# A change to a kernel

A Trainium2 kernel in raw Bass. Each change is traced through the code before it is run; then its result is given, and at the end why.

## The inputs

From the reference program:

~~~python
D_MODEL = 1024
BATCH = 1
SEQ = 256
DEPTH = 2
PLE_DIM = 256
NORM_EPS = 1e-6
MASK_VALUE = -1e30
SWA_Q_HEADS = 8
SWA_KV_HEADS = 2
SWA_HEAD_DIM = 64
SWA_WINDOW = 128
ROT_DIM = SWA_HEAD_DIM // 4
ROPE_THETA = 500000.0
GLA_HEADS = 4
GLA_DK = 64
GLA_DV = 128
GLA_GATE_RANK = 16
GLA_GATE_NORM = 16.0
GLA_CHUNK = 64
GDN_HEADS = 4
GDN_DK = 128
GDN_DV = 128
GDN_CONV = 4
GDN_CHUNK = 64
N_BRANCH = 3
N_GROUPS = 4
EXPERTS_PER_GROUP = 8
N_EXPERTS = N_GROUPS * EXPERTS_PER_GROUP
EXPERT_FF = 512
TOP_K = 2
MOE_BLOCK = 128
SWA_Q = SWA_Q_HEADS * SWA_HEAD_DIM
SWA_KV = SWA_KV_HEADS * SWA_HEAD_DIM
GLA_K = GLA_HEADS * GLA_DK
GLA_V = GLA_HEADS * GLA_DV
GDN_K = GDN_HEADS * GDN_DK
GDN_V = GDN_HEADS * GDN_DV
GDN_QKV = 2 * GDN_K + GDN_V
IN_SPLITS = (SWA_Q, SWA_KV, SWA_KV,
             GLA_K, GLA_K, GLA_V, GLA_GATE_RANK, GLA_V,
             GDN_QKV, GDN_HEADS, GDN_HEADS, GDN_V,
             N_BRANCH * D_MODEL)
IN_DIM = sum(IN_SPLITS)
~~~

The reference program's inputs, by name, type and shape:

~~~text
x: float32 [1, 256, 1024]
p: float32 [2, 1, 256, 256]
positions: int32 [1, 256]
attn_norm: float32 [2, 1024]
w_in: float32 [2, 1024, 7448]
q_norm: float32 [2, 64]
k_norm: float32 [2, 64]
sinks: float32 [2, 8]
gla_wa2: float32 [2, 16, 256]
gla_ba: float32 [2, 256]
gla_norm: float32 [2, 128]
gdn_conv: float32 [2, 4, 1536]
gdn_a_log: float32 [2, 4]
gdn_dt_bias: float32 [2, 4]
gdn_norm: float32 [2, 128]
w_br_a: float32 [2, 512, 1024]
w_br_b: float32 [2, 512, 1024]
w_br_c: float32 [2, 512, 1024]
w_o: float32 [2, 1024, 1024]
ffn_norm: float32 [2, 1024]
w_coarse: float32 [2, 1024, 4]
b_coarse: float32 [2, 4]
w_fine: float32 [2, 1024, 32]
b_fine: float32 [2, 32]
w_gate_e: float32 [2, 32, 1024, 512]
w_up_e: float32 [2, 32, 1024, 512]
w_down_e: float32 [2, 32, 512, 1024]
ple_norm: float32 [2, 1024]
w_ple_gate: float32 [2, 1024, 1024]
w_ple: float32 [2, 256, 1024]
~~~

## The kernel

This version passes the check below. Parts that the changes do not touch are left out, as marked.

~~~python
from contextlib import ExitStack
import numpy as np
import concourse.bass as bass
from concourse import mybir
F32 = mybir.dt.float32
I32 = mybir.dt.int32
ALU = mybir.AluOpType
ACT = mybir.ActivationFunctionType
AX = mybir.AxisListType
P = 128
D = 1024
SEQ = 256
T = SEQ // P
KT = D // P
EPS = 1e-6
BIG = 1e30
HEADS_A, KV_A, HD_A = 8, 2, 64
QK_A = (HEADS_A + KV_A) * HD_A
ROT = HD_A // 4
HALF = ROT // 2
H = 4
DK_B = 64
CHUNK = 64
RANK = 16
E = 32
GROUPS = 4
PER_GROUP = E // GROUPS
PAIRS = E // 2
FF = 512
FT = FF // P
CAP = 64
ROUNDS_MAX = 32
ROUNDS_LIMIT = PAIRS + 2 * SEQ // (CAP + 1)
PLE = 256
SLOT = 8 * 520
C_AQ, C_AK, C_BQ, C_BK, C_BV, C_LR, C_BR = 0, 512, 768, 1024, 1280, 1792, 1808
C_CQKV, C_BETA, C_CG, C_GATE = 2320, 3856, 3864, 4376
STATIC = [
# ... lines 39 to 48 left out
 J_GA0, J_WA, J_GA1, J_WO0, J_WO1, J_ROUTER, J_PG0, J_PG1, J_PLE) = range(24)
BEFORE_MOE = J_ROUTER + 1
NS = len(STATIC)
# ... lines 52 to 54 left out
LEVELS = 6
def _tables():
    t = {}
    t["ident"] = _s == _c
    t["causal"] = (_s <= _c) & _same
    t["after"] = (_s > _c) & _same
    t["chunk0"] = np.broadcast_to(_s < CHUNK, (P, P))
    t["chunk1"] = np.broadcast_to(_s >= CHUNK, (P, P))
    t["not_causal_big"] = np.where((_s <= _c) & _same, 0.0, BIG)
    for l in range(LEVELS):
        b = 1 << l
        t[f"level{l}"] = (_s // (2 * b) == _c // (2 * b)) & (_s // b % 2 == 0) & (_c // b % 2 == 1)
    t["ones"] = np.ones((P, P))
    t["before"] = _s < _c
    t["swa0"] = np.where(_c <= _s, 0.0, -BIG)
    k = np.arange(2 * P)[None, :]
    t["swa1"] = np.where((k > _s) & (k <= _s + P), 0.0, -BIG)
    t["pair_diag"] = (_s // DK_B) == (k // P)
    t["iota64"] = np.broadcast_to(np.arange(CAP), (P, CAP))
    t["iota32"] = np.broadcast_to(np.arange(ROUNDS_MAX), (P, ROUNDS_MAX))
    t["desc32"] = np.broadcast_to(E - np.arange(E), (P, E))
    t["desc4"] = np.broadcast_to(GROUPS - np.arange(GROUPS), (P, GROUPS))
    inv = (1.0 / (np.float32(500000.0) ** (np.arange(0, ROT, 2, dtype=np.float32) / np.float32(ROT))))
    t["inv_freq"] = np.broadcast_to(inv.astype(np.float32), (P, HALF))
    t["eps"] = np.full((P, 1), EPS)
    t["eps4"] = np.full((P, 1), 4 * EPS)
    t["one"] = np.ones((P, 1))
    at, off, parts = {}, 0, []
    for name, a in t.items():
        at[name] = (off, a.shape[1])
        off += a.shape[1]
        parts.append(np.asarray(a, np.float32))
    return at, np.concatenate(parts, 1)
TABLE_AT, TABLES = _tables()
ROWS = {"qk_gain": QK_A, "gla_norm": 128, "gdn_norm": 128, "sinks": HEADS_A, "dt_bias": H, "a_log": H,
        "b_router": 36}
ROW_AT, _o = {}, 0
for _n, _w in ROWS.items():
    ROW_AT[_n] = (_o, _w)
    _o += _w
ROW_N = _o
COLS = {"attn_norm": KT, "ffn_norm": KT, "ple_norm": KT, "conv": 48}
# ... lines 97 to 100 left out
COL_N = _o
class Signal:
    def __init__(self, sem, per):
        self.sem, self.per = sem, per
    def at(self, layer, k):
        return layer * self.per + k
def build(nc, a):
    with ExitStack() as ctx:
        _build(nc, a, ctx)
def _build(nc, a, ctx):
    L_N = a["x_layers"]
    def sb(name, shape, dt=F32):
        return ctx.enter_context(nc.sbuf_tensor(name, shape, dt))
    def signal(name, per=1):
        return Signal(ctx.enter_context(nc.semaphore(name)), per)
    ring = sb("ring", [P, 6, SLOT])
    tab = sb("tab", [P, TABLES.shape[1]])
# ... lines 118 to 125 left out
    posi = sb("posi", [P, T], I32)
    small = sb("small", [P, 512])
    big_a = sb("big_a", [P, 14848])
    ps = ctx.enter_context(nc.psum_tensor("ps", [P, 8, 512], F32))
    class Arena:
        def __init__(self, ap):
            self.ap, self.off, self.size = ap, 0, ap.shape[1]
        def take(self, *dims, at=None):
            n = int(np.prod(dims))
            off = self.off if at is None else at
            if at is None:
                self.off += n
            assert off + n <= self.size, (off + n, self.size)
            v = self.ap[:, off:off + n]
            if len(dims) == 2:
                return v.rearrange("p (a b) -> p a b", a=dims[0])
            if len(dims) == 3:
                return v.rearrange("p (a b c) -> p a b c", a=dims[0], b=dims[1])
            return v
    A = Arena(big_a[:, :])
    scratch = Arena(ring[:, 3:6, :].rearrange("p s n -> p (s n)"))
    def table(name):
        o, n = TABLE_AT[name]
        return tab[:, o:o + n]
    def row(name):
        o, n = ROW_AT[name]
        return rows[:, o:o + n]
    def col(name):
        o, n = COL_AT[name]
        return cols[:, o:o + n]
    ident = table("ident")
    causal, after = table("causal"), table("after")
# ... lines 158 to 169 left out
    kg = scratch.take(T, 512)
    kd = scratch.take(T, 512)
    decT = scratch.take(T, 4, P)
    AT = scratch.take(T, 4, P)
    lower = scratch.take(T, 4, P)
    X = scratch.take(T, 4, P)
    XT = scratch.take(T, 4, P)
    Pm = scratch.take(T, 4, P)
    attG = scratch.take(T, 4, P)
    vnew = scratch.take(T, 512)
# ... lines 180 to 186 left out
    def in_h(i):
        return h_flat[:, 512 * i:512 * (i + 1)].rearrange("p (t n) -> p t n", t=T)
# ... lines 189 to 204 left out
    M = Arena(big_a[:, :])
# ... lines 206 to 237 left out
    def sm(*dims):
        n = int(np.prod(dims))
        v = small[:, so[0]:so[0] + n]
        so[0] += n
        assert so[0] <= 512
        if len(dims) == 2:
            return v.rearrange("p (a b) -> p a b", a=dims[0])
        if len(dims) == 3:
            return v.rearrange("p (a b c) -> p a b c", a=dims[0], b=dims[1])
        return v
# ... lines 248 to 252 left out
    beta = sm(T, H)
# ... lines 254 to 256 left out
    expG = sm(T, 4, H)
    negG = sm(T, H)
    betaG = sm(T, H)
# ... lines 260 to 263 left out
    den = sm(T, HEADS_A)
    esink = sm(T, HEADS_A)
    ra = [sm(T, 10, HALF) for _ in range(1)][0]
    so2 = sb("rope_tmp", [P, 3, T, 10, HALF])
    sso = sm(T, H)
    gmx = sm(T)
    m1 = sm(T)
# ... lines 271 to 275 left out
    pk = sm(T)
    s_tab = signal("tables_loaded")
    s_x0 = signal("x_loaded")
    s_par = signal("params_loaded", 3)
    s_par_used = signal("params_used")
    s_pin = signal("ple_input_loaded")
    s_slot = [signal(f"slot{i}_loaded") for i in range(6)]
    s_static_used = signal("static_chunk_used", NS)
# ... lines 284 to 309 left out
    s_trc_p = signal("c_transposed", 4)
    s_trc = signal("c_transposed_taken", 4)
    s_qd = signal("q_decayed")
# ... lines 313 to 322 left out
    s_wu_p = signal("w_u_products", T)
    s_wu = signal("w_u_ready", T)
    s_ws = signal("w_state", 3)
    s_vn = signal("v_new_ready", 4)
# ... lines 327 to 337 left out
    s_mg = signal("merge_added", 12)
# ... lines 339 to 363 left out
    s_mT = signal("merged_taken", 4)
# ... lines 365 to 395 left out
    def plan(eng, L, at, lo, hi):
        return eng.value_load(tbl[0:1, bass.ds(L * 64 + at, 1)], min_val=lo, max_val=hi)
    block = ctx.enter_context(nc.Block())
    def slot_view(j):
        name, c0, n = STATIC[j]
        kt = {"w_br_a": 4, "w_br_b": 4, "w_br_c": 4, "w_ple": 2}.get(name, KT)
        return ring[:, j % 3, 0:kt * n].rearrange("p (k n) -> p k n", k=kt)
    def chunk_used(L, j):
        return L * NS + 3 + j + 1
    def slot_loaded(L, j):
        return 16 * (L * (NS // 3 + PAIRS) + j // 3 + 1 + (PAIRS if j >= BEFORE_MOE else 0))
    def pair_loaded(L, c, pair):
        if c < 3:
            return 16 * (L * (NS // 3 + PAIRS) + BEFORE_MOE // 3 + pair + 1)
        return 16 * (L * PAIRS + pair + 1)
    @block.sync
    def _(sp):
        sp.dma_start(tab[:, :], a["tables"]).then_inc(s_tab.sem, 16)
        sp.dma_start(posi[:, :], a["positions"].rearrange("(t p) -> p t", p=P),
                     allow_slow_non_contiguous=True).then_inc(s_tab.sem, 16)
        sp.dma_start(x[:, :, :], a["x"].rearrange("(t p) d -> p t d", p=P)).then_inc(s_x0.sem, 16)
        moe = {"w_gate_e": a["w_gate_e"].rearrange("l e (p k) n -> (l e) p (k n)", k=KT),
               "w_up_e": a["w_up_e"].rearrange("l e (p k) n -> (l e) p (k n)", k=KT),
               "w_down_e": a["w_down_e"].rearrange("l e (p k) n -> (l e) p (k n)", k=FT)}
        def one(ap, i):
            return ap[bass.ds(i, 1)]
        with sp.Fori(0, L_N) as L:
            sp.wait_ge(s_par_used.sem, s_par_used.at(L, 1))
            sp.dma_start(cols[:, :], one(a["cols"], L).rearrange("l p n -> (l p) n")).then_inc(s_par.sem, 16)
            sp.dma_start(rows[:, :], one(a["rows"], L).rearrange("l n -> (l n)").partition_broadcast(P)
                         ).then_inc(s_par.sem, 16)
            sp.dma_start(wa2[:, :], one(a["wa2"], L).rearrange("l k n -> (l k) n")).then_inc(s_par.sem, 16)
            def load_static(j):
                name, c0, n = STATIC[j]
                kt = slot_view(j).shape[1]
                src = one(a[name], L)[:, :, c0:c0 + n].rearrange("l (p k) n -> (l p) k n", k=kt)
                sp.dma_start(slot_view(j), src).then_inc(s_slot[j % 3].sem, 16)
            for j in range(BEFORE_MOE):
                if j != J_AQ:
                    sp.wait_ge(s_static_used.sem, chunk_used(L, j - 2 if j == J_BK else j - 3))
                load_static(j)
            def load_pair(i, c):
                name = ("w_gate_e", "w_up_e", "w_down_e")[c // 2]
                src = one(moe[name], L * E + 2 * i + c % 2).rearrange("l p n -> (l p) n")
                sp.dma_start(ring[:, c, 0:4096], src).then_inc(s_slot[c].sem, 16)
            for c in range(3):
                sp.wait_ge(s_static_used.sem, chunk_used(L, BEFORE_MOE + c - 3))
                load_pair(0, c)
            sp.wait_ge(s_mT.sem, s_mT.at(L, 4))
            for c in range(3, 6):
                load_pair(0, c)
            sp.wait_ge(s_tbl.sem, L + 1)
            total = plan(sp, L, ROUNDS_MAX + PAIRS - 1, 1, 4096)
            with sp.Fori(1, PAIRS) as i:
                done = plan(sp, L, ROUNDS_MAX - 1 + i, 1, 4096)
                for s, c in ((s_gate, 0), (s_gate, 1), (s_up, 2), (s_up, 3), (s_down, 4), (s_down, 5)):
                    if c % 2 == 0:
                        sp.wait_ge(s.sem, done)
                    load_pair(i, c)
            sp.wait_ge(s_gate.sem, total)
            load_static(J_PG0)
            load_static(J_PG1)
            sp.wait_ge(s_up.sem, total)
            load_static(J_PLE)
        for t in range(T):
            sp.wait_ge(s_pg.sem, 4 * L_N + (3 if t == 0 else 4))
            sp.dma_start(a["out"].rearrange("(t p) d -> p t d", p=P)[:, t, :], x[:, t, :]).then_inc(s_out.sem, 16)
        sp.wait_ge(s_out.sem, 16 * T)
    @block.gpsimd
    def _(pool):
        pool.memset(blrT[:, :], 1.0).then_inc(s_zero.sem, 1)
        with pool.Fori(0, L_N) as L:
            for l in range(LEVELS):
                for t in range(T):
                    if l == 0:
                        pool.wait_ge(s_A.sem, s_A.at(L, t + 1))
                    else:
                        pool.wait_ge(s_P_p.sem, s_P_p.at(L, 2 * (l - 1) + t + 1))
                    pool.tensor_tensor(lower[:, t], AT[:, t],
                                       table(f"level{l}").unsqueeze(1).broadcast_to([P, 4, P]),
                                       ALU.mult).then_inc(s_lv.sem, 1)
            pool.wait_ge(s_wo.sem, s_wo.at(L, 1))
            pool.dma_start(pin, a["p"][bass.ds(L, 1)].rearrange("l (t p) n -> p (l t) n", p=P)
                           ).then_inc(s_pin.sem, 16)
            pool.memset(ye, 0.0)
            pool.memset(selwT, 0.0).then_inc(s_init.sem, 1)
    @block.tensor
    def _(pe):
        mm = nc.tensor.matmul
        tr = nc.tensor.transpose
        for c in range(3):
            pe.sem_inc(s_static_used.sem, 1)
        pe.sem_inc(s_swT_p.sem, 1)
        pe.wait_ge(s_tab.sem, 32)
        with pe.Fori(0, L_N) as L:
            def transpose_h(n):
                for t in range(T):
                    pe.wait_ge(s_h.sem, s_h.at(L, n * T + t + 1))
                    for q in range(2):
                        for k in range(4):
                            last = tr(ps[:, 4 + 2 * t + q, k * P:(k + 1) * P], h[:, t, 4 * q + k:D:KT], ident)
                        last.then_inc(s_hTp.sem, 1)
            def token_major(j, t, bank, c0, n, at=0):
                w = slot_view(j)
                for k in range(w.shape[1]):
                    last = mm(ps[:, bank, at:at + n], hT[:, k, t * P:(t + 1) * P], w[:, k, c0:c0 + n],
                              start=(k == 0), stop=(k == w.shape[1] - 1))
                return last
            def need(j):
                pe.wait_ge(s_slot[j % 3].sem, slot_loaded(L, j))
            transpose_h(0)
            pe.wait_ge(s_hT.sem, s_hT.at(L, 4))
            def channel_group(g):
                need(J_CQ + g)
                w = slot_view(J_CQ + g)
                if g == 2:
                    pe.wait_ge(s_conv_y.sem, s_conv_y.at(L, 1))
                for m in range(4):
                    b = (0 if g % 2 == 0 else 6) + m // 2
                    for k in range(KT):
                        last = mm(ps[:, b, (m % 2) * SEQ:(m % 2 + 1) * SEQ], w[:, k, m * P:(m + 1) * P],
                                  hT[:, k, :], start=(k == 0), stop=(k == KT - 1))
                last.then_inc(s_static_used.sem, 1)
            def conv_transposes(g):
                pe.wait_ge(s_conv_s.sem, s_conv_s.at(L, g + 1))
                if g:
                    pe.wait_ge(s_ct.sem, s_ct.at(L, g))
                for t in range(T):
                    for m in range(4):
                        last = tr(ps[:, 2 + t, m * P:(m + 1) * P], conv_y[:, m, t * P:(t + 1) * P], ident)
                last.then_inc(s_ct_p.sem, 1)
# ... lines 527 to 564 left out
            def c_transposes(i, src, b, ready):
                ready()
                for t in range(T):
                    for hh in range(H):
                        last = tr(ps[:, b + t, hh * P:(hh + 1) * P], src[:, t, hh * P:(hh + 1) * P], ident)
                last.then_inc(s_trc_p.sem, 1)
            def k_ready():
                pe.wait_ge(s_kqn.sem, L + 1)
                pe.wait_ge(s_pj_act.sem, s_pj_act.at(L, 1))
                pe.wait_ge(s_G.sem, s_G.at(L, 2))
# ... lines 575 to 580 left out
            def kb_ready():
                pe.wait_ge(s_kb.sem, L + 1)
                pe.wait_ge(s_pj_dve.sem, s_pj_dve.at(L, 2))
            c_transposes(1, tmpk, 4, kb_ready)
            def q_ready():
                pe.wait_ge(s_trc.sem, s_trc.at(L, 1))
# ... lines 587 to 600 left out
            def qd_ready():
                pe.wait_ge(s_qd.sem, L + 1)
            c_transposes(3, ct[:, :, 0:512], 6, qd_ready)
            units = [(J_BK, 0), (J_BK, 1), (J_AQ, 0), (J_AQ, 1)]
            def unit(i):
                j, t = units[i]
                if t == 0:
                    need(j)
                    pe.wait_ge(s_pj_act.sem, s_pj_act.at(L, 2 + i // 2))
                last = token_major(j, t, t, 0, 512)
                if t == 1:
                    last.then_inc(s_static_used.sem, 1)
# ... lines 613 to 644 left out
            for t in range(T):
# ... lines 646 to 649 left out
                for hh in range(H):
                    last = mm(ps[:, 4 + t, hh * P:(hh + 1) * P], XT[:, t, hh, :],
                              ct[:, t, 1024 + hh * P:1024 + (hh + 1) * P], start=True, stop=True)
                last.then_inc(s_wu_p.sem, 1)
            def scan(n):
                t, r = n // 2, CHUNK * (n % 2)
                if n:
                    pe.wait_ge(s_S.sem, s_S.at(L, n))
                    m = CHUNK if r == 0 else P
                    for hh in range(H):
                        last = mm(ps[0:m, 6, hh * P:(hh + 1) * P], wT[:, hh, t * P:t * P + m], Sc[:, hh, :],
                                  start=True, stop=True)
                    last.then_inc(s_ws.sem, 1)
                if n == 0:
                    pe.wait_ge(s_wu.sem, s_wu.at(L, 2))
                if n:
                    for hh in range(H):
                        mm(ps[r:r + CHUNK, 2 + t, hh * P:(hh + 1) * P], qdT_c[:, hh, t * P + r:t * P + r + CHUNK],
                           Sc[:, hh, :], start=(hh == 0), stop=(hh == H - 1), skip_group_check=True)
                pe.wait_ge(s_vn.sem, s_vn.at(L, n + 1))
                if n < 3:
                    for hh in range(H):
                        last = mm(ps[:, 7, hh * P:(hh + 1) * P], kd[r:r + CHUNK, t, hh * P:(hh + 1) * P],
                                  vnew[r:r + CHUNK, t, hh * P:(hh + 1) * P], start=True, stop=True)
                    last.then_inc(s_ds.sem, 1)
                if r:
                    for half in range(2):
                        o = CHUNK * half
                        for hh in range(H):
                            last = mm(ps[o:o + CHUNK, 2 + t, hh * P:(hh + 1) * P], attG[:, t, hh, o:o + CHUNK],
                                      vnew[:, t, hh * P:(hh + 1) * P],
                                      start=(t == 0 and half == 0 and hh == 0), stop=(hh == H - 1), skip_group_check=True)
                    last.then_inc(s_oc.sem, 1)
            def gla_state_product(n):
                t, r = n // 2, CHUNK * (n % 2)
                b = 1 - n % 2
                if n == 2:
                    pe.wait_ge(s_Sb.sem, s_Sb.at(L, 1))
                for g in range(2):
                    last = mm(ps[:, b, g * 256:(g + 1) * 256], kdb[r:r + CHUNK, t, g * P:(g + 1) * P],
                              bt[r:r + CHUNK, t, 512 + g * 256:512 + (g + 1) * 256], start=True, stop=True)
                last.then_inc(s_du_p.sem, 1)
            scan(0)
            pe.wait_ge(s_lar.sem, L + 1)
            for t in range(T):
                mm(ps[:, 0, t * 256:(t + 1) * 256], causal, la[:, t, :], start=True, stop=True)
            for t in range(T):
# ... lines 697 to 725 left out
            for t in range(T):
# ... lines 727 to 740 left out
                last.then_inc(s_oc.sem, 1)
            def y_transposes(n):
                pe.wait_ge(s_y.sem, s_y.at(L, n + 1))
                for t in range(T):
                    for k in range(4):
                        last = tr(ps[:, 6 + t, k * P:(k + 1) * P], y_of[n][:, t, k:512:4], ident)
                last.then_inc(s_yT_p.sem, 1)
            def merge_gates(n, jg):
                need(jg)
                for t in range(T):
                    if n:
                        pe.wait_ge(s_mg.sem, s_mg.at(L, 4 * n + t - 1))
                    last = token_major(jg, t, t, 0, 512)
                last.then_inc(s_static_used.sem, 1)
            def branch_product(t, f, jg):
                w = slot_view(jg + 1)
                for k in range(4):
                    last = mm(ps[:, 2 + t, :], yT[:, k, t * P:(t + 1) * P], w[:, k, f * 512:(f + 1) * 512],
                              start=(k == 0), stop=(k == 3))
                return last
            def merge_first(n, jg):
                need(jg + 1)
                pe.wait_ge(s_yT.sem, s_yT.at(L, n + 1))
                for t in range(T):
                    branch_product(t, 0, jg).then_inc(s_gt_p.sem, 1)
            def merge_second(n, jg):
                need(jg + 2)
                pe.wait_ge(s_mg.sem, s_mg.at(L, 4 * n + 1))
                token_major(jg + 2, 0, 0, 0, 512)
                branch_product(0, 1, jg).then_inc(s_gt_p.sem, 1)
                pe.wait_ge(s_mg.sem, s_mg.at(L, 4 * n + 2))
                branch_product(1, 1, jg).then_inc(s_static_used.sem, 1)
                token_major(jg + 2, 1, 1, 0, 512).then_inc(s_static_used.sem, 1)
            merge_gates(0, J_GC0)
            y_transposes(0)
            merge_first(0, J_GC0)
            merge_second(0, J_GC0)
# ... lines 778 to 782 left out
                tr(ps[:, 6, t * P:(t + 1) * P], aq[:, t, 512:640], ident)
                last = tr(ps[:, 6, 256 + t * P:256 + (t + 1) * P], kswap[:, t, :], ident)
            last.then_inc(s_tra_p.sem, 1)
            merge_gates(1, J_GB0)
            def score(hh, t, out):
                r = HD_A * (hh % 2)
                kv = hh // (HEADS_A // KV_A)
                keys = (kTa if kv == hh % 2 else kTb)[r:r + HD_A, 0:P * (t + 1)]
                return mm(out, qT_a[r:r + HD_A, hh // 2, t * P:(t + 1) * P], keys, start=True, stop=True)
            pe.wait_ge(s_tra.sem, L + 1)
            for hh in range(HEADS_A):
                last = score(hh, 0, ps[:, 4 + hh % 2, (hh // 2) * P:(hh // 2 + 1) * P])
            last.then_inc(s_sc_p.sem, 1)
            y_transposes(1)
            merge_first(1, J_GB0)
            pe.wait_ge(s_sc.sem, s_sc.at(L, 1))
            for hh in range(HEADS_A):
                b = (6, 4)[hh % 2] + hh // 4
                last = score(hh, 1, ps[:, b, (hh // 2 % 2) * SEQ:(hh // 2 % 2 + 1) * SEQ])
            last.then_inc(s_sc_p.sem, 1)
            merge_second(1, J_GB0)
            merge_gates(2, J_GA0)
            pe.wait_ge(s_pe.sem, L + 1)
            for i in range(6):
                if i >= 4:
# ... lines 808 to 818 left out
                                  start=(kb == 0), stop=(kb == t))
                last.then_inc(s_pv.sem, 1)
            y_transposes(2)
            merge_first(2, J_GA0)
            merge_second(2, J_GA0)
            pe.wait_ge(s_mg.sem, s_mg.at(L, 12))
            for t in range(T):
                for q in range(2):
                    for k in range(4):
                        last = tr(ps[:, 4 + 2 * t + q, k * P:(k + 1) * P], merged[:, t, 4 * q + k:D:KT], ident)
                    last.then_inc(s_mT_p.sem, 1)
            pe.wait_ge(s_mT.sem, s_mT.at(L, 4))
            for f in range(2):
                need(J_WO0 + f)
                for t in range(T):
                    token_major(J_WO0 + f, t, 2 * f + t, 0, 512).then_inc((s_wo, s_static_used)[t].sem, 1)
            transpose_h(1)
            pe.wait_ge(s_hT.sem, s_hT.at(L, 8))
            need(J_ROUTER)
            for t in range(T):
                last = token_major(J_ROUTER, t, 6, 0, 36, at=64 * t)
            last.then_inc(s_static_used.sem, 1)
            pe.wait_ge(s_init.sem, L + 1)
            for t in range(T):
# ... lines 843 to 849 left out
            mm(ps[:, 7, 2 * E:3 * E], table("ones"), chosen[:, 0, :], start=True, stop=False)
            mm(ps[:, 7, 2 * E:3 * E], table("ones"), chosen[:, 1, :], start=False, stop=True).then_inc(s_pos_p.sem, 1)
            def gather():
                for k in range(KT):
                    for t in range(T):
                        last = mm(ps[:, 4 + k // 4, (k % 4) * P:(k % 4 + 1) * P], h[:, t, k:D:KT],
                                  sel[:, t].rearrange("p j s -> p (j s)"), start=(t == 0), stop=(t == T - 1))
                last.then_inc(s_ga.sem, 1)
            def scatter():
                for t in range(T):
                    for f in range(2):
                        last = mm(ps[:, 2 * t + f, :], selwT[:, t * P:(t + 1) * P], ye[:, f * 512:(f + 1) * 512],
                                  start=False, stop=False, skip_group_check=True)
                return last
# ... lines 864 to 919 left out
            for f in range(2):
                need(J_PG0 + f)
                for t in range(T):
# ... lines 923 to 927 left out
                    if t == 1:
                        last.then_inc(s_static_used.sem, 1)
                    for k in range(2):
                        last = mm(ps[:, b + 1, :], pinT[:, k, t * P:(t + 1) * P], w[:, k, f * 512:(f + 1) * 512],
                                  start=(k == 0), stop=(k == 1))
                    last.then_inc((s_pg_p if i < 3 else s_static_used).sem, 1)
    @block.scalar
    def _(act):
        def fn(*args, **kw):
            return nc.scalar.activation(*args, **kw)
        eps, one = table("eps"), table("one")
        def table_of(function):
            fn(warm[:, 0:1], one, function)
        act.wait_ge(s_trig.sem, 1)
        fn(cossin[:, :, :, :], cossin[:, :, :, :], ACT.Sin).then_inc(s_trigd.sem, 1)
        act.sem_inc(s_swT.sem, 1)
        act.sem_inc(s_hg.sem, 1)
        act.sem_inc(s_ye.sem, 1)
        act.wait_ge(s_x0.sem, 16)
        with act.Fori(0, L_N) as L:
            def rms_of_x(n):
                for t in range(T):
                    if n == 0:
                        act.wait_ge(s_pg.sem, 4 * L + 3 + t)
                    else:
                        act.wait_ge(s_x.sem, s_x.at(L, (n - 1) * T + t + 1))
                    fn(h[:, t, :], x[:, t, :], ACT.Square, accum_out=ss[:, t:t + 1])
                    act.drain()
                    fn(rms[:, t:t + 1], ss[:, t:t + 1], ACT.Sqrt, scale=1.0 / D, bias=eps).then_inc(s_ss.sem, 1)
            rms_of_x(0)
            table_of(ACT.Tanh)
            act.wait_ge(s_par.sem, 48 * (L + 1))
            fn(nea, row("a_log"), ACT.Exp)
            for g in range(3):
                act.wait_ge(s_conv_y.sem, s_conv_y.at(L, g + 1))
                fn(conv_e, conv_y, ACT.Tanh, scale=0.5).then_inc(s_conv_e.sem, 1)
                if g == 2:
                    act.wait_ge(s_static_used.sem, chunk_used(L, J_CG))
                    fn(ba.rearrange("p t n -> p (t n)"), ps[:, 6, 0:16], ACT.Copy).then_inc(s_beta_e.sem, 1)
                    fn(cg, ps[:, 4:6, :], ACT.Tanh, scale=0.5).then_inc(s_gexp.sem, 1)
# ... lines 968 to 970 left out
                fn(ct[:, :, g * 512:(g + 1) * 512], ps[:, 2:4, :], ACT.Copy, scale=0.5
                   ).then_inc(s_ct.sem, 1)
            act.wait_ge(s_static_used.sem, chunk_used(L, J_BVT))
            act.wait_ge(s_zero.sem, 1)
            fn(blrT[0:RANK, :], ps[0:RANK, 7, 0:SEQ], ACT.Copy)
# ... lines 976 to 980 left out
            act.wait_ge(s_nsq.sem, L + 1)
            fn(ssq, ssq, ACT.Sqrt, bias=eps).then_inc(s_nr.sem, 1)
            act.wait_ge(s_G_p.sem, L + 1)
            fn(expG.rearrange("p t a h -> p (t a h)"), ps[:, 6, 64:96], ACT.Exp).then_inc(s_G.sem, 1)
            fn(negG, ps[:, 6, 64:96].rearrange("p (t a) -> p t a", t=T)[:, :, 0:4], ACT.Copy, scale=-1.0
               ).then_inc(s_G.sem, 1)
            act.wait_ge(s_static_used.sem, chunk_used(L, J_BR))
            fn(br, ps[:, 4:6, :], ACT.Tanh, scale=0.5).then_inc(s_gexp.sem, 1)
            def take_c(i, dst, b):
                act.wait_ge(s_trc_p.sem, s_trc_p.at(L, i + 1))
                for t in range(T):
                    last = fn(dst[:, :, t * P:(t + 1) * P], ps[:, b + t, :].rearrange("p (h n) -> p h n", h=H),
                              ACT.Copy)
                last.then_inc(s_trc.sem, 1)
            take_c(0, kT_c, 6)
            act.drain()
            for t in range(T):
                act.wait_ge(s_dm.sem, s_dm.at(L, t + 1))
                for hh in range(H):
                    last = fn(decT[:, t, hh, :], decT[:, t, hh, :], ACT.Exp, bias=negG[:, t, hh:hh + 1])
                last.then_inc(s_dec.sem, 1)
            act.wait_ge(s_static_used.sem, chunk_used(L, J_AKV))
            fn(aq[:, :, 512:768], ps[:, 0:2, 0:256], ACT.Copy)
            fn(bt[:, :, 0:256], ps[:, 0:2, 256:512], ACT.Copy).then_inc(s_pj_act.sem, 1)
# ... lines 1005 to 1007 left out
            for l in range(LEVELS):
# ... lines 1009 to 1013 left out
                if l in (1, 3):
                    act.wait_ge(s_static_used.sem, chunk_used(L, J_BK + l // 2))
                    if l == 1:
                        last = fn(bt[:, :, 256:768], ps[:, 0:2, :], ACT.Copy)
# ... lines 1018 to 1024 left out
            for t in range(T):
                act.wait_ge(s_wu_p.sem, s_wu_p.at(L, t + 1))
                act.wait_ge(s_trc.sem, s_trc.at(L, 4))
                fn(wT[:, :, t * P:(t + 1) * P], ps[:, 2 + t, :].rearrange("p (h n) -> p h n", h=H), ACT.Copy)
                fn(u[:, t, :], ps[:, 4 + t, :], ACT.Copy).then_inc(s_wu.sem, 1)
            act.wait_ge(s_b_p.sem, L + 1)
            fn(eb.rearrange("p t n -> p (t n)"), ps[:, 0, :], ACT.Exp)
            fn(enb.rearrange("p t n -> p (t n)"), ps[:, 0, :], ACT.Exp, scale=-1.0)
# ... lines 1033 to 1037 left out
            def o_norm(n):
                act.wait_ge(s_on.sem, s_on.at(L, n + 1))
                fn(sso, sso, ACT.Sqrt, scale=4.0 / P, bias=table("eps4")).then_inc(s_onr.sem, 1)
            table_of(ACT.Sqrt)
            o_norm(0)
            o_norm(1)
            act.wait_ge(s_asq.sem, L + 1)
            fn(ssa, ssa, ACT.Sqrt, scale=1.0 / HD_A, bias=eps).then_inc(s_ar.sem, 1)
            def take_yT(n):
                act.wait_ge(s_yT_p.sem, s_yT_p.at(L, n + 1))
                for t in range(T):
                    last = fn(yT[:, :, t * P:(t + 1) * P], ps[:, 6 + t, :].rearrange("p (k n) -> p k n", k=4), ACT.Copy)
                last.then_inc(s_yT.sem, 1)
            def gate(i):
                if i % 4 < 3:
                    act.wait_ge(s_gt_p.sem, s_gt_p.at(L, 3 * (i // 4) + i % 4 + 1))
                else:
                    act.wait_ge(s_static_used.sem, chunk_used(L, J_GC1 + 3 * (i // 4)))
                if i >= 2:
                    act.wait_ge(s_mg.sem, s_mg.at(L, i - 1))
                fn(tmpA[:, i % 2, :], ps[:, i % 2, :], ACT.Tanh, scale=0.5).then_inc(s_gt_e.sem, 1)
            table_of(ACT.Tanh)
# ... lines 1060 to 1117 left out
            for i in range(4):
                if i < 3:
                    act.wait_ge(s_pg_p.sem, s_pg_p.at(L, i + 1))
                else:
                    act.wait_ge(s_static_used.sem, chunk_used(L, J_PLE))
                fn(gtmp[:, i % 2, :], ps[:, 2 * (i % 2), :], ACT.Tanh, scale=0.5).then_inc(s_pg_e.sem, 1)
            table_of(ACT.Sqrt)
    @block.vector
    def _(dve):
        v = nc.vector
        tt, ts, stt = v.tensor_tensor, v.tensor_scalar, v.scalar_tensor_tensor
        def over(ap, shape):
            return ap.broadcast_to(shape)
        dve.sem_inc(s_par_used.sem, 1)
        for _i in range(4):
            dve.sem_inc(s_pg.sem, 1)
        dve.wait_ge(s_tab.sem, 32)
        trig = so2[:, :, :, :, :].rearrange("p a t h n -> p (a t h n)")
        n_trig = 2 * T * HALF
        posf, kf2, ang2 = trig[:, 0:T], trig[:, 16:16 + n_trig], trig[:, 64:64 + n_trig]
        kf = kf2.rearrange("p (w t n) -> p w t n", w=2, t=T)
        ang = ang2.rearrange("p (w t n) -> p w t n", w=2, t=T)
        v.tensor_copy(posf, posi[:, :])
        dve.drain()
        for w in range(2):
            tt(ang[:, w], over(posf.unsqueeze(2), [P, T, HALF]), over(table("inv_freq").unsqueeze(1), [P, T, HALF]),
               ALU.mult)
        dve.drain()
        for w in range(2):
# ... lines 1147 to 1160 left out
        dve.drain()
        ts(cossin[:, :, :, :], ang, 3.1415925, -3.1415925, ALU.min, ALU.max).then_inc(s_trig.sem, 1)
        v.memset(base_f[:, :], 0.0)
        dve.wait_ge(s_x0.sem, 16)
        dve.wait_ge(s_trigd.sem, 1)
        with dve.Fori(0, L_N) as L:
            def normed(n, t):
                dve.wait_ge(s_ss.sem, s_ss.at(L, n * T + t + 1))
                v.reciprocal(rstd[:, t:t + 1], rms[:, t:t + 1])
                dve.drain()
                ts(h[:, t, :], x[:, t, :], rstd[:, t:t + 1], None, ALU.mult).then_inc(s_h.sem, 1)
            def take_hT(n, gain):
                if n == 0:
                    dve.wait_ge(s_par.sem, 48 * (L + 1))
                for q in range(4):
                    t, half = divmod(q, 2)
                    dve.wait_ge(s_hTp.sem, s_hTp.at(L, 4 * n + q + 1))
                    tt(hT[:, 4 * half:4 * half + 4, t * P:(t + 1) * P],
                       ps[:, 4 + q, :].rearrange("p (k n) -> p k n", k=4),
                       over(col(gain)[:, 4 * half:4 * half + 4].unsqueeze(2), [P, 4, P]), ALU.mult
                       ).then_inc(s_hT.sem, 1)
            def twice_gated(out, half_tanh, gated):
                return stt(out=out, in0=half_tanh, scalar=1.0, in1=gated, op0=ALU.add, op1=ALU.mult)
# ... lines 1184 to 1187 left out
            def conv(g):
                b = 0 if g % 2 == 0 else 6
                dve.wait_ge(s_static_used.sem, chunk_used(L, J_CQ + g))
                if g:
                    dve.wait_ge(s_ct_p.sem, s_ct_p.at(L, g))
# ... lines 1193 to 1224 left out
            def heads(ap):
                return ap.rearrange("p t (h n) -> p t h n", n=P)
# ... lines 1227 to 1239 left out
            qc, kc, vc = ct[:, :, 0:512], ct[:, :, 512:1024], ct[:, :, 1024:1536]
            def by_head(out, in0, scale, **kw):
                return tt(heads(out), heads(in0), over(scale.unsqueeze(3), [P, T, H, P]), ALU.mult)
            by_head(kc, kc, ssq[:, :, 4:8])
            by_head(qc, qc, ssq[:, :, 0:4]).then_inc(s_kqn.sem, 1)
            dve.drain()
            by_head(tmpk, kc, beta).then_inc(s_kb.sem, 1)
            by_head(vc, vc, beta)
            dve.wait_ge(s_gexp.sem, s_gexp.at(L, 2))
            twice_gated(br, br, ps[:, 4:6, :]).then_inc(s_pj_dve.sem, 1)
            dve.wait_ge(s_G.sem, s_G.at(L, 2))
            tt(betaG, beta, expG[:, :, 0, :], ALU.mult)
            dve.drain()
            by_head(kg, kc, betaG)
            by_head(kd, kc, expG[:, :, 1, :])
            for t in range(T):
                dve.wait_ge(s_Gr_p.sem, s_Gr_p.at(L, t + 1))
                tt(decT[:, t], ps[:, 2 + t, :].rearrange("p (h n) -> p h n", h=H),
                   over(table("not_causal_big").unsqueeze(1), [P, 4, P]), ALU.subtract).then_inc(s_dm.sem, 1)
            for t in range(T):
                dve.wait_ge(s_dec.sem, s_dec.at(L, t + 1))
                dve.wait_ge(s_A_p.sem, s_A_p.at(L, t + 1))
                tt(AT[:, t], ps[:, 2 + t, :].rearrange("p (h n) -> p h n", h=H), decT[:, t], ALU.mult
                   ).then_inc(s_A.sem, 1)
            for t in range(T):
                dve.wait_ge(s_at_p.sem, s_at_p.at(L, t + 1))
                tt(attG[:, t], ps[:, 4 + t, :].rearrange("p (h n) -> p h n", h=H), decT[:, t], ALU.mult
                   ).then_inc(s_at.sem, 1)
            dve.wait_ge(s_trc_p.sem, s_trc_p.at(L, 3))
            by_head(qc, qc, expG[:, :, 0, :]).then_inc(s_qd.sem, 1)
            for l in range(LEVELS):
                for t in range(T):
                    dve.wait_ge(s_D_p.sem, s_D_p.at(L, 2 * l + t + 1))
# ... lines 1273 to 1276 left out
                    tt(XT[:, t], XT[:, t] if l else idb, ps[:, 4 + t, :].rearrange("p (h n) -> p h n", h=H),
                       ALU.subtract).then_inc(s_X.sem, 1)
                dve.drain()
            def scan_v(n):
                t, r = n // 2, CHUNK * (n % 2)
                rs = slice(r, r + CHUNK)
                if n == 0:
                    dve.wait_ge(s_wu.sem, s_wu.at(L, 2))
                    v.tensor_copy(vnew[rs, t, :], u[rs, t, :]).then_inc(s_vn.sem, 1)
                else:
                    dve.wait_ge(s_ws.sem, s_ws.at(L, n))
                    tt(vnew[rs, t, :], u[rs, t, :], ps[rs, 6, :], ALU.subtract).then_inc(s_vn.sem, 1)
            def scan_S(n):
                t = n // 2
                dve.wait_ge(s_ds.sem, s_ds.at(L, n + 1))
                new = ps[:, 7, :].rearrange("p (h n) -> p h n", h=H)
                if n == 0:
                    v.tensor_copy(Sc, new).then_inc(s_S.sem, 1)
                else:
                    tt(Sc, Sc, over(expG[:, t, 2 + n % 2, :].unsqueeze(2), [P, H, P]), ALU.mult)
                    dve.drain()
                    tt(Sc, Sc, new, ALU.add).then_inc(s_S.sem, 1)
                dve.drain()
# ... lines 1300 to 1357 left out
            def merge(i):
                f, t = (i % 4) // 2, i % 2
                e = tmpA[:, t, :]
                dve.wait_ge(s_gt_e.sem, s_gt_e.at(L, i + 1))
                dst = merged[:, t, f * 512:(f + 1) * 512]
                if i < 4:
                    twice_gated(dst, e, ps[:, 2 + t, :]).then_inc(s_mg.sem, 1)
                else:
                    twice_gated(e, e, ps[:, 2 + t, :])
                    dve.drain()
                    tt(dst, dst, e, ALU.add).then_inc(s_mg.sem, 1)
# ... lines 1369 to 1462 left out
            def first_max(dst, vals, top, desc):
                for t in range(T):
                    stt(out=dst[:, t, :], in0=vals[:, t, :], scalar=top[:, t:t + 1], in1=desc, op0=ALU.is_equal,
                        op1=ALU.mult)
                dve.drain()
                v.tensor_reduce(pk, dst, AX.X, ALU.max)
                dve.drain()
                tt(dst, dst, over(pk.unsqueeze(2), [P, T, E]), ALU.is_equal)
                dve.drain()
# ... lines 1472 to 1503 left out
            def select(dst, pair, offset):
                for t in range(T):
                    last = stt(out=dst[:, t], in0=over(posm[:, t, bass.ds(pair * 2, 2)].unsqueeze(2), [P, 2, CAP]),
                               scalar=offset, in1=over(table("iota64").unsqueeze(1), [P, 2, CAP]),
                               op0=ALU.subtract, op1=ALU.is_equal)
                return last
# ... lines 1510 to 1548 left out
            def take_gathered():
                for half in range(2):
                    last = tt(xgT[:, 4 * half:4 * half + 4, :], ps[:, 4 + half, :].rearrange("p (k n) -> p k n", k=4),
                              over(col("ffn_norm")[:, 4 * half:4 * half + 4].unsqueeze(2), [P, 4, P]), ALU.mult)
                last.then_inc(s_xg.sem, 1)
# ... lines 1554 to 1605 left out
def kernel(**inputs):
# ... lines 1607 to 1609 left out
    L = i["w_in"].shape[0]
    def by_feature(g):
        return g.reshape(L, P, -1)
    conv = i["gdn_conv"].transpose(0, 2, 1).reshape(L, 12, P, 4).transpose(0, 2, 1, 3).reshape(L, P, 48)
    arrays = {
# ... lines 1615 to 1620 left out
        "rows": np.concatenate([np.tile(i["q_norm"], (1, HEADS_A)), np.tile(i["k_norm"], (1, KV_A)), i["gla_norm"],
# ... lines 1622 to 1632 left out
    for name, v in arrays.items():
        v = np.ascontiguousarray(v)
        feed[f"in_{name}"] = v
        a[name] = nc.dram_tensor(f"in_{name}", v.shape, mybir.dt.from_np(v.dtype), kind="ExternalInput").ap()
    a["out"] = nc.dram_tensor("out_x", (SEQ, D), F32, kind="ExternalOutput").ap()
# ... lines 1638 to 1641 left out
~~~

## The check

Each version is built for the chip and then run in the instruction-level simulator with its race detector on. The run must end, and the outputs must be finite and agree with the reference within bounds. A version can fail by a data race, a semaphore race, a deadlock, NaN or inf, wrong values, a read of memory that it has not written, or a refusal by the build. The simulator fills memory that was never written with NaN and refuses most reads of bytes that still belong to an earlier tile.

## Change 1, to the kernel above

~~~diff
--- before.py
+++ after.py
@@ -74,8 +74,6 @@
     t["iota32"] = np.broadcast_to(np.arange(ROUNDS_MAX), (P, ROUNDS_MAX))
     t["desc32"] = np.broadcast_to(E - np.arange(E), (P, E))
     t["desc4"] = np.broadcast_to(GROUPS - np.arange(GROUPS), (P, GROUPS))
-    inv = (1.0 / (np.float32(500000.0) ** (np.arange(0, ROT, 2, dtype=np.float32) / np.float32(ROT))))
-    t["inv_freq"] = np.broadcast_to(inv.astype(np.float32), (P, HALF))
     t["eps"] = np.full((P, 1), EPS)
     t["eps4"] = np.full((P, 1), 4 * EPS)
     t["one"] = np.ones((P, 1))
@@ -86,6 +84,7 @@
         parts.append(np.asarray(a, np.float32))
     return at, np.concatenate(parts, 1)
 TABLE_AT, TABLES = _tables()
+INV_FREQ = (1.0 / (np.float32(500000.0) ** (np.arange(0, ROT, 2, dtype=np.float32) / np.float32(ROT)))).astype(np.float32)
 ROWS = {"qk_gain": QK_A, "gla_norm": 128, "gdn_norm": 128, "sinks": HEADS_A, "dt_bias": H, "a_log": H,
         "b_router": 36}
 ROW_AT, _o = {}, 0
@@ -264,6 +263,7 @@
     den = sm(T, HEADS_A)
     esink = sm(T, HEADS_A)
     ra = [sm(T, 10, HALF) for _ in range(1)][0]
+    inv_freq = sb("inv_freq", [P, HALF])
     so2 = sb("rope_tmp", [P, 3, T, 10, HALF])
     sso = sm(T, H)
     gmx = sm(T)
@@ -276,6 +276,7 @@
     pk = sm(T)
     s_tab = signal("tables_loaded")
     s_x0 = signal("x_loaded")
+    s_posi = signal("positions_loaded")
     s_par = signal("params_loaded", 3)
     s_par_used = signal("params_used")
     s_pin = signal("ple_input_loaded")
@@ -410,10 +411,10 @@
         return 16 * (L * PAIRS + pair + 1)
     @block.sync
     def _(sp):
+        sp.dma_start(posi[:, :], a["positions"].rearrange("(t p) -> p t", p=P),
+                     allow_slow_non_contiguous=True).then_inc(s_posi.sem, 16)
+        sp.dma_start(x[:, :, :], a["x"].rearrange("(t p) d -> p t d", p=P)).then_inc(s_x0.sem, 16)
         sp.dma_start(tab[:, :], a["tables"]).then_inc(s_tab.sem, 16)
-        sp.dma_start(posi[:, :], a["positions"].rearrange("(t p) -> p t", p=P),
-                     allow_slow_non_contiguous=True).then_inc(s_tab.sem, 16)
-        sp.dma_start(x[:, :, :], a["x"].rearrange("(t p) d -> p t d", p=P)).then_inc(s_x0.sem, 16)
         moe = {"w_gate_e": a["w_gate_e"].rearrange("l e (p k) n -> (l e) p (k n)", k=KT),
                "w_up_e": a["w_up_e"].rearrange("l e (p k) n -> (l e) p (k n)", k=KT),
                "w_down_e": a["w_down_e"].rearrange("l e (p k) n -> (l e) p (k n)", k=FT)}
@@ -486,7 +487,7 @@
         for c in range(3):
             pe.sem_inc(s_static_used.sem, 1)
         pe.sem_inc(s_swT_p.sem, 1)
-        pe.wait_ge(s_tab.sem, 32)
+        pe.wait_ge(s_tab.sem, 16)
         with pe.Fori(0, L_N) as L:
             def transpose_h(n):
                 for t in range(T):
@@ -660,8 +661,6 @@
                         last = mm(ps[0:m, 6, hh * P:(hh + 1) * P], wT[:, hh, t * P:t * P + m], Sc[:, hh, :],
                                   start=True, stop=True)
                     last.then_inc(s_ws.sem, 1)
-                if n == 0:
-                    pe.wait_ge(s_wu.sem, s_wu.at(L, 2))
                 if n:
                     for hh in range(H):
                         mm(ps[r:r + CHUNK, 2 + t, hh * P:(hh + 1) * P], qdT_c[:, hh, t * P + r:t * P + r + CHUNK],
@@ -690,6 +689,7 @@
                               bt[r:r + CHUNK, t, 512 + g * 256:512 + (g + 1) * 256], start=True, stop=True)
                 last.then_inc(s_du_p.sem, 1)
             scan(0)
+            pe.wait_ge(s_wu.sem, s_wu.at(L, 2))
             pe.wait_ge(s_lar.sem, L + 1)
             for t in range(T):
                 mm(ps[:, 0, t * 256:(t + 1) * 256], causal, la[:, t, :], start=True, stop=True)
@@ -745,13 +745,14 @@
                     for k in range(4):
                         last = tr(ps[:, 6 + t, k * P:(k + 1) * P], y_of[n][:, t, k:512:4], ident)
                 last.then_inc(s_yT_p.sem, 1)
-            def merge_gates(n, jg):
-                need(jg)
-                for t in range(T):
-                    if n:
-                        pe.wait_ge(s_mg.sem, s_mg.at(L, 4 * n + t - 1))
-                    last = token_major(jg, t, t, 0, 512)
-                last.then_inc(s_static_used.sem, 1)
+            def merge_gate(n, jg, t):
+                if t == 0:
+                    need(jg)
+                if n:
+                    pe.wait_ge(s_mg.sem, s_mg.at(L, 4 * n + t - 1))
+                last = token_major(jg, t, t, 0, 512)
+                if t == T - 1:
+                    last.then_inc(s_static_used.sem, 1)
             def branch_product(t, f, jg):
                 w = slot_view(jg + 1)
                 for k in range(4):
@@ -771,7 +772,8 @@
                 pe.wait_ge(s_mg.sem, s_mg.at(L, 4 * n + 2))
                 branch_product(1, 1, jg).then_inc(s_static_used.sem, 1)
                 token_major(jg + 2, 1, 1, 0, 512).then_inc(s_static_used.sem, 1)
-            merge_gates(0, J_GC0)
+            merge_gate(0, J_GC0, 0)
+            merge_gate(0, J_GC0, 1)
             y_transposes(0)
             merge_first(0, J_GC0)
             merge_second(0, J_GC0)
@@ -783,17 +785,18 @@
                 tr(ps[:, 6, t * P:(t + 1) * P], aq[:, t, 512:640], ident)
                 last = tr(ps[:, 6, 256 + t * P:256 + (t + 1) * P], kswap[:, t, :], ident)
             last.then_inc(s_tra_p.sem, 1)
-            merge_gates(1, J_GB0)
+            merge_gate(1, J_GB0, 0)
+            merge_gate(1, J_GB0, 1)
             def score(hh, t, out):
                 r = HD_A * (hh % 2)
                 kv = hh // (HEADS_A // KV_A)
                 keys = (kTa if kv == hh % 2 else kTb)[r:r + HD_A, 0:P * (t + 1)]
                 return mm(out, qT_a[r:r + HD_A, hh // 2, t * P:(t + 1) * P], keys, start=True, stop=True)
             pe.wait_ge(s_tra.sem, L + 1)
+            y_transposes(1)
             for hh in range(HEADS_A):
                 last = score(hh, 0, ps[:, 4 + hh % 2, (hh // 2) * P:(hh // 2 + 1) * P])
             last.then_inc(s_sc_p.sem, 1)
-            y_transposes(1)
             merge_first(1, J_GB0)
             pe.wait_ge(s_sc.sem, s_sc.at(L, 1))
             for hh in range(HEADS_A):
@@ -801,7 +804,7 @@
                 last = score(hh, 1, ps[:, b, (hh // 2 % 2) * SEQ:(hh // 2 % 2 + 1) * SEQ])
             last.then_inc(s_sc_p.sem, 1)
             merge_second(1, J_GB0)
-            merge_gates(2, J_GA0)
+            merge_gate(2, J_GA0, 0)
             pe.wait_ge(s_pe.sem, L + 1)
             for i in range(6):
                 if i >= 4:
@@ -819,18 +822,20 @@
                                   start=(kb == 0), stop=(kb == t))
                 last.then_inc(s_pv.sem, 1)
             y_transposes(2)
+            merge_gate(2, J_GA0, 1)
             merge_first(2, J_GA0)
             merge_second(2, J_GA0)
-            pe.wait_ge(s_mg.sem, s_mg.at(L, 12))
-            for t in range(T):
+            for t in range(T):
+                pe.wait_ge(s_mg.sem, s_mg.at(L, 11 + t))
                 for q in range(2):
                     for k in range(4):
                         last = tr(ps[:, 4 + 2 * t + q, k * P:(k + 1) * P], merged[:, t, 4 * q + k:D:KT], ident)
                     last.then_inc(s_mT_p.sem, 1)
-            pe.wait_ge(s_mT.sem, s_mT.at(L, 4))
             for f in range(2):
                 need(J_WO0 + f)
                 for t in range(T):
+                    if f == 0:
+                        pe.wait_ge(s_mT.sem, s_mT.at(L, 2 * t + 2))
                     token_major(J_WO0 + f, t, 2 * f + t, 0, 512).then_inc((s_wo, s_static_used)[t].sem, 1)
             transpose_h(1)
             pe.wait_ge(s_hT.sem, s_hT.at(L, 8))
@@ -954,6 +959,7 @@
                     fn(h[:, t, :], x[:, t, :], ACT.Square, accum_out=ss[:, t:t + 1])
                     act.drain()
                     fn(rms[:, t:t + 1], ss[:, t:t + 1], ACT.Sqrt, scale=1.0 / D, bias=eps).then_inc(s_ss.sem, 1)
+            table_of(ACT.Sqrt)
             rms_of_x(0)
             table_of(ACT.Tanh)
             act.wait_ge(s_par.sem, 48 * (L + 1))
@@ -1121,7 +1127,6 @@
                 else:
                     act.wait_ge(s_static_used.sem, chunk_used(L, J_PLE))
                 fn(gtmp[:, i % 2, :], ps[:, 2 * (i % 2), :], ACT.Tanh, scale=0.5).then_inc(s_pg_e.sem, 1)
-            table_of(ACT.Sqrt)
     @block.vector
     def _(dve):
         v = nc.vector
@@ -1131,7 +1136,9 @@
         dve.sem_inc(s_par_used.sem, 1)
         for _i in range(4):
             dve.sem_inc(s_pg.sem, 1)
-        dve.wait_ge(s_tab.sem, 32)
+        for n in range(HALF):
+            v.memset(inv_freq[:, n:n + 1], float(INV_FREQ[n]))
+        dve.wait_ge(s_posi.sem, 16)
         trig = so2[:, :, :, :, :].rearrange("p a t h n -> p (a t h n)")
         n_trig = 2 * T * HALF
         posf, kf2, ang2 = trig[:, 0:T], trig[:, 16:16 + n_trig], trig[:, 64:64 + n_trig]
@@ -1140,7 +1147,7 @@
         v.tensor_copy(posf, posi[:, :])
         dve.drain()
         for w in range(2):
-            tt(ang[:, w], over(posf.unsqueeze(2), [P, T, HALF]), over(table("inv_freq").unsqueeze(1), [P, T, HALF]),
+            tt(ang[:, w], over(posf.unsqueeze(2), [P, T, HALF]), over(inv_freq[:, :].unsqueeze(1), [P, T, HALF]),
                ALU.mult)
         dve.drain()
         for w in range(2):
@@ -1163,6 +1170,7 @@
         v.memset(base_f[:, :], 0.0)
         dve.wait_ge(s_x0.sem, 16)
         dve.wait_ge(s_trigd.sem, 1)
+        dve.wait_ge(s_tab.sem, 16)
         with dve.Fori(0, L_N) as L:
             def normed(n, t):
                 dve.wait_ge(s_ss.sem, s_ss.at(L, n * T + t + 1))
@@ -1248,25 +1256,25 @@
             dve.wait_ge(s_gexp.sem, s_gexp.at(L, 2))
             twice_gated(br, br, ps[:, 4:6, :]).then_inc(s_pj_dve.sem, 1)
             dve.wait_ge(s_G.sem, s_G.at(L, 2))
-            tt(betaG, beta, expG[:, :, 0, :], ALU.mult)
-            dve.drain()
-            by_head(kg, kc, betaG)
-            by_head(kd, kc, expG[:, :, 1, :])
             for t in range(T):
                 dve.wait_ge(s_Gr_p.sem, s_Gr_p.at(L, t + 1))
                 tt(decT[:, t], ps[:, 2 + t, :].rearrange("p (h n) -> p h n", h=H),
                    over(table("not_causal_big").unsqueeze(1), [P, 4, P]), ALU.subtract).then_inc(s_dm.sem, 1)
+            tt(betaG, beta, expG[:, :, 0, :], ALU.mult)
+            dve.drain()
+            by_head(kg, kc, betaG)
+            by_head(kd, kc, expG[:, :, 1, :])
             for t in range(T):
                 dve.wait_ge(s_dec.sem, s_dec.at(L, t + 1))
                 dve.wait_ge(s_A_p.sem, s_A_p.at(L, t + 1))
                 tt(AT[:, t], ps[:, 2 + t, :].rearrange("p (h n) -> p h n", h=H), decT[:, t], ALU.mult
                    ).then_inc(s_A.sem, 1)
+            dve.wait_ge(s_trc_p.sem, s_trc_p.at(L, 3))
+            by_head(qc, qc, expG[:, :, 0, :]).then_inc(s_qd.sem, 1)
             for t in range(T):
                 dve.wait_ge(s_at_p.sem, s_at_p.at(L, t + 1))
                 tt(attG[:, t], ps[:, 4 + t, :].rearrange("p (h n) -> p h n", h=H), decT[:, t], ALU.mult
                    ).then_inc(s_at.sem, 1)
-            dve.wait_ge(s_trc_p.sem, s_trc_p.at(L, 3))
-            by_head(qc, qc, expG[:, :, 0, :]).then_inc(s_qd.sem, 1)
             for l in range(LEVELS):
                 for t in range(T):
                     dve.wait_ge(s_D_p.sem, s_D_p.at(L, 2 * l + t + 1))
@@ -1281,8 +1289,8 @@
                 t, r = n // 2, CHUNK * (n % 2)
                 rs = slice(r, r + CHUNK)
                 if n == 0:
-                    dve.wait_ge(s_wu.sem, s_wu.at(L, 2))
-                    v.tensor_copy(vnew[rs, t, :], u[rs, t, :]).then_inc(s_vn.sem, 1)
+                    dve.wait_ge(s_wu_p.sem, s_wu_p.at(L, 1))
+                    v.tensor_copy(vnew[rs, t, :], ps[rs, 4, :]).then_inc(s_vn.sem, 1)
                 else:
                     dve.wait_ge(s_ws.sem, s_ws.at(L, n))
                     tt(vnew[rs, t, :], u[rs, t, :], ps[rs, 6, :], ALU.subtract).then_inc(s_vn.sem, 1)
~~~

### Trace

**1. The hunks in order.**
- Tables: `inv_freq` leaves `tab`; `INV_FREQ` becomes a host array.
- Memory: new SBUF `inv_freq` [128, 8] F32, 32 bytes per partition; new semaphore `s_posi`.
- SP: order becomes positions (`s_posi`), x (`s_x0`), tables (`s_tab`, now 16 in total).
- PE: first wait is `s_tab` 16.
- PE scan: the `s_wu` wait moves from inside `scan(0)` to behind it; banks 7, 4 and 2 are involved.
- PE merge: `merge_gates` is split by t. In branch 2, t=1 (bank 1) moves behind `y_transposes(2)`; `y_transposes(1)` (banks 6, 7) moves before the first scores (banks 4, 5).
- PE merged transposes wait `s_mg` 11, then 12; output products wait `s_mT` 2, then 4.
- ACT: `table_of(ACT.Sqrt)` moves from the loop end to the loop start.
- DVE preamble: eight memsets, wait on `s_posi`, and a later `s_tab` wait.
- DVE body: kg/kd behind decT, `qc` decay before attG.
- DVE `scan_v(0)` reads `ps[rs, 4, :]` after `s_wu_p` 1.

**2. inv_freq.** Who writes the eight columns before they are read? `v.memset(inv_freq[:, n:n + 1], float(INV_FREQ[n]))` runs for n = 0 to 7, and ROT=16 gives HALF=8, so all columns are covered. The reader is the `tt(ang[:, w], ...)` on the same engine. Between them stands `dve.drain()` after the `posf` copy. That drain closes both same-engine dependencies. Two SBUF inputs, both starting at partition 0, are legal.

**3. posi.** `v.tensor_copy(posf, posi[:, :])` needs the positions DMA. `s_posi` receives one increment of 16 and DVE waits for 16, the full count, which the Trainium skill names as the only value that means the data has landed. Closed.

**4. Who waits for tab now?** Three engines must be checked.
- PE: `pe.wait_ge(s_tab.sem, 16)` stands before its loop. Ordered.
- DVE: `dve.wait_ge(s_tab.sem, 16)` stands before its loop. Lines 1147 to 1160 of the trig setup are left out; no printed preamble line reads `tab` now.
- GpSimd: it reads `level{l}` after `s_A` 1, which DVE increments inside its loop. Ordered through DVE.
- ACT: its lines from the start of the block are printed without a gap. It waits `s_trig` 1, does the Sin, makes three `sem_inc`s, waits `s_x0` 16, and enters the loop. Trip L=0 begins with `table_of(ACT.Sqrt)`, which is `fn(warm[:, 0:1], one, function)` with `one = table("one")`, a column of `tab`.

Does `s_trig` carry the table load to ACT? Before the change DVE waited `s_tab` 32 ahead of everything, so `s_trig` implied the tables. Now the increment comes from `ts(cossin...).then_inc(s_trig.sem, 1)`, behind `s_posi` only, and the DVE wait on `s_tab` comes after it. It carries nothing about `tab`.

Does `s_x0` carry it? The x DMA is issued before the tables DMA, so its completion can say nothing of a later one. The Trainium skill's DMA page also says completion is not FIFO per issuing engine.

**5. The next ACT reads.** `rms_of_x(0)`, t=0, waits `s_pg` at 3. DVE gives four increments at the very start of its block, before any wait, so this passes. Then Square of x is issued, a drain, and `fn(rms..., ACT.Sqrt, scale=1.0 / D, bias=eps)` reads `eps`, another column of `tab`. No wait on `s_tab`, or on anything after it, lies between. So two reads of `tab` in trip 0 are unordered with the DMA that writes it. The x transfer is 128 × 2048 × 4 = 1 MiB and the table load is issued after it, so the early read may well find unwritten bytes. The missing ordering itself holds on every schedule.

**6. scan_v(0) and bank 4.** PE increments `s_wu_p` to 1 after t=0's products, the last of which is in bank 4. ACT waits 1, then `s_trc` 4, copies bank 2, then `fn(u[:, t, :], ps[:, 4 + t, :], ACT.Copy)` reads bank 4. DVE now waits `s_wu_p` 1 and reads `ps[0:64, 4, :]`. Two engines read quadrants 0 and 1 of bank 4 with no order between them. The PSUM page of the Trainium skill counts a ScalarE read with a VectorE read as a collision. About 570 ns of bank-2 copy by ACT against about 660 ns for the DVE copy makes an overlap possible, not certain. A second fault of the same class.

**7. scan(0) on PE.** It waits `s_vn` 1 and writes bank 7. Formerly `s_wu` 2 implied `s_trc` 4, the take of `c_transposes(3, ..., 6)` from banks 6 and 7. Whether PE meets `s_trc` 4 in lines 613 to 649 is left out; this stays open. For scan(1), `u` and bank 2 are covered by `s_wu` 2 behind `scan(0)`.

**8. Merge and output.** Merges 8 to 11 are (f0,t0), (f0,t1), (f1,t0), (f1,t1). `s_mg` 11 means merge 10 is done, so `merged[:, 0]` is complete; 12 completes t=1. Bank 0's last reader is gate 10, before merge 10; bank 1's is gate 11, before merge 11. The product f=0, t=0 reads only hT columns 0 to 127 after `s_mT` 2, and t=1 waits 4. f=1 follows with all four met. The taker of `s_mT` is left out. The late t=1 gate waits `s_mg` 8, already met by merge 7, and the order of `s_static_used` increments is kept as printed.

**9. y_transposes(1) earlier.** Banks 6, 7 are free after `s_tra`. A deadlock would need DVE to want `s_sc_p` before the second `s_y`; those lines are left out.

**10. DVE reorder.** kg and kd remain ahead of AT and vnew, and betaG keeps its drain. `qc` is rewritten after `s_trc_p` 3, so its transposes have read it. No printed line breaks.

**11. Weighing.** Step 5's finding is met first and on every schedule: ACT reads `one` and `eps` from `tab` without any order against the tables DMA. The bank-4 pair comes later and falls in the same class. NaN or an unwritten read would be the consequence of that missing order, so the race detector is expected to name a data race first.

Verdict before the run: it fails with a data race (chance of passing: 3 in 100).

### Result

The version read memory that it had not written, or went out of bounds.

~~~text
RuntimeError: Attempt to read data for sbuf tensor tab (id: 7) accessed memory that's uninitialized
~~~

## Trying a fix

Steps 4 and 5 found it: `tab` in the message is the tensor behind ACT's unordered `one` and `eps`. ACT needs its own `s_tab` wait before its loop. The same slip, a dropped wait that carried other orderings, underlies step 6; waiting for `s_wu` 1 restores that order.

~~~diff
--- before.py
+++ after.py
@@ -950,4 +950,5 @@
         act.sem_inc(s_ye.sem, 1)
         act.wait_ge(s_x0.sem, 16)
+        act.wait_ge(s_tab.sem, 16)
         with act.Fori(0, L_N) as L:
             def rms_of_x(n):
@@ -1290,5 +1291,5 @@
                 rs = slice(r, r + CHUNK)
                 if n == 0:
-                    dve.wait_ge(s_wu_p.sem, s_wu_p.at(L, 1))
+                    dve.wait_ge(s_wu.sem, s_wu.at(L, 1))
                     v.tensor_copy(vnew[rs, t, :], ps[rs, 4, :]).then_inc(s_vn.sem, 1)
                 else:
~~~

ACT now starts its loop after the table load's full 16, and the Sin that feeds `s_trigd` still precedes that wait. `s_wu` 1 follows ACT's bank-4 copy and `s_trc` 4, and `s_vn` passes both to PE. Neither producer waits on the new waiter, so no printed cycle arises. The remaining risk is the left-out code around the moved transposes and the `qc` decay, where a hidden wait could still fail; passing is likely. Chance of passing: 83 in 100.

The patched version passed the check.

The run confirms the table order, though it was not made on a chip. Whether the run needed the bank 4 hunk is not shown, since no run tested it alone. That step 7's order was missing is not shown either: whether PE meets `s_trc` 4 elsewhere lies in left-out lines. That hunk gives up the `s_wu_p` 1 start, so the `vnew` copy follows ScalarE's `u` copy. Waiting `s_tab` before DVE's `s_trig` increment would also order the tables. "Neither producer waits on the new waiter" is false: ACT waits for DVE's `s_dm`, incremented earlier.

## Why change 1 failed

What decides is the missing wait in the code: the tables have landed only at the full count of their DMA's semaphore, and nothing that ScalarE waited for carried that count. DVE's first wait, `s_tab` 32, had protected ScalarE's reads through `s_trig`. A chip could be harmed too: ScalarE could take stale SBUF bytes as `eps` (not run). The bank 4 read pair is a separate fault that no run reported.

The trace in hindsight. Steps 4 and 5 found the cause; step 11 went wrong in naming the result. It said that "the race detector is expected to name a data race first", although step 5 had noted that the early read "may well find unwritten bytes". That the race report comes before the memory check was assumed without checking. The one printed load of `tab` is issued after the 1 MiB x load, so ScalarE's first read of `one` could meet bytes never written, which pointed to a read of unwritten memory as the result.

Step 4 says that three engines must be checked but goes on to check four (PE, DVE, GpSimd and ACT); its conclusion stands. Step 5 counts two unordered reads of `tab`, but there are at least four: the Sqrt for t=1 reads `eps` again, behind `s_pg` 4 only, and `table_of(ACT.Tanh)` reads `one` again. In step 6 the time of about 660 ns for DVE follows from (120 + 512)/0.96 on the errata table, and ScalarE's about 570 ns from (172 + 512)/1.2; both are estimates, and the overlap was not run.

To carry over. When a DMA is moved, or a shared wait is weakened or moved later, list every engine that reads the buffer, constant and bias operands included, and find the wait that now carries its completion. If the buffer has one writer and the reader runs ahead of it, the run can stop at an uninitialized read rather than at a race report.
